# A change to a kernel

A Trainium2 kernel in raw Bass. Each change is traced through the code before it is run; then its result is given, and at the end why.

## The inputs

From the reference program:

~~~python
D_MODEL = 1024
BATCH = 1
SEQ = 512
DEPTH = 2
GRID_W = 64
CTX_LEN = 256
N_MIXERS = 4
GROUP_W = D_MODEL // N_MIXERS
MIX_W = N_MIXERS * GROUP_W
HEAD_DIM = 64
N_FOURIER = GROUP_W // HEAD_DIM
N_DIFF = GROUP_W // HEAD_DIM
DIFF_QK = HEAD_DIM // 2
DIFF_V = HEAD_DIM
N_NA = GROUP_W // HEAD_DIM
NA_KH_MAX = 8
NA_KW = 16
N_GMLP = GROUP_W // HEAD_DIM
CHUNK = 128
D_FF = 2816
CONV_W = 3
ROPE_BASE = 10000.0
Q_BLOCK = 128
EPS = 1e-6
IN_W = GROUP_W + 3 * GROUP_W + 3 * GROUP_W + 2 * GROUP_W
A_HEADS = 8
A_KV_HEADS = 2
A_HEAD_DIM = 64
A_WIDTH = A_HEADS * A_HEAD_DIM
IDX_HEADS = 8
IDX_DIM = 32
TOPK_MAX = 256
ROPE_THETA = 500000.0
ROPE_FRACTION = 4
SC_WIDTH = 512
SC_CONV = 3
RW_HEADS = 8
RW_HEAD_DIM = 64
RW_WIDTH = RW_HEADS * RW_HEAD_DIM
RW_W_LORA = 64
RW_A_LORA = 64
RW_G_LORA = 128
RW_IN = 3 * RW_WIDTH + RW_W_LORA + RW_A_LORA + RW_G_LORA
RW_GN_EPS = 64e-5
N_BRANCH = 3
BRANCH_WIDTH = 512
FFN_CONV = 3
RMS_EPS = 1e-6
POS_OFFSET_MAX = 4096
N_IN = sum(IN_SIZES)
def setup_inputs(seed=0):
    out = dict(first_inputs(seed))
    for name, value in second_inputs(seed + 1).items():
        if name != "x":
            out[name + "_2"] = value
    return out
def setup_inputs(seed=0):
    import zlib
    import numpy as np
    out = dict(_drawn_inputs(seed))
    spreads = {}
    factors = {'g_mix': 4.42,
     'g_ffn': 3.213,
     'diff_qn': 8.0,
     'diff_kn': 8.0,
     'diff_subln': 19.977,
     'na_qn': 8.0,
     'na_kn': 8.0,
     'na_rpb': 44.782,
     'gmlp_norm': 7.207,
     'gmlp_b': 7.324,
     'ffn_conv_b': 3.436,
     'b_gate_2': 7.65,
     'rw_k_k_2': 197.639,
     'rw_ln_w_2': 40.448,
     'rw_ln_b_2': 36.51,
     'norm_ffn_2': 13.396,
     'norm_final_2': 23.195,
     'norm_mix_2': 2.927,
     'rw_r_k_2': 3.626}
    for name, (base, spread) in spreads.items():
        noise = np.random.default_rng([zlib.crc32(name.encode()), seed]).standard_normal(out[name].shape)
        drawn = base * np.exp(spread * noise) if base else spread * noise
        out[name] = jnp.asarray(drawn.astype(out[name].dtype))
    for name, factor in factors.items():
        out[name] = (out[name] * factor).astype(out[name].dtype)
    return out
~~~

## The kernel

This version passes the check below. Parts that the changes do not touch are left out, as marked.

~~~python
from contextlib import ExitStack
import math
import numpy as np
import concourse.bass as bass
from concourse import mybir
F32 = mybir.dt.float32
F32R = mybir.dt.float32r
I32 = mybir.dt.int32
ALU = mybir.AluOpType
ACT = mybir.ActivationFunctionType
AX = mybir.AxisListType.X
MUL, ADD, SUB, MAXO, MINO = ALU.mult, ALU.add, ALU.subtract, ALU.max, ALU.min
# ... lines 13 to 77 left out
    at, cols = {}, 0
    for k, v in parts.items():
        at[k] = (cols, v.shape[1])
# ... lines 81 to 104 left out
    def up(self, *point):
        self.count += 1
        assert self.value.setdefault(point, self.count) == self.count, point
        return self.sem, 1
    def at(self, *point):
        return self.sem, self.value[point] if Counting.over else self.value.get(point, 0)
# ... lines 111 to 117 left out
    def wait_ge(self, *pairs):
        for sem, value in pairs:
            if self.seen.get(sem.name, 0) < value:
                self.seen[sem.name] = value
                self.e.wait_ge(sem, value)
def program(nc, d):
    ctx = ExitStack()
    with ctx:
# ... lines 126 to 159 left out
        ps = ctx.enter_context(nc.psum_tensor("ps", [P, 8, 512], F32))
# ... lines 161 to 165 left out
        def vc(name, i, n=1):
            a, m = VEC[name]
            assert i + n <= m
            return vec[:, a + i:a + i + n]
        def bank(i):
            return ps[:, i, :]
# ... lines 172 to 204 left out
        sum_mm, mod_mm, lin_mm, stat_mm, rot_mm, qk_mm, turn_mm, pv_mm, loc_mm, sub_mm, fed = (
# ... lines 206 to 208 left out
        silu_a, mod_a, sq_a, norm_a, h_a, pw_a, lin_a, head_a, loc_a, soft_a, wt_a, pv_a, sub_a, whi_a, split_a, ffn_a, rope_a, idx_a, rw_a, gate_a = (
            signal(n) for n in ("silu_a", "mod_a", "sq_a", "norm_a", "h_a", "pw_a", "lin_a", "head_a", "loc_a", "soft_a", "wt_a", "pv_a", "sub_a",
                                "whi_a", "split_a", "ffn_a", "rope_a", "idx_a", "rw_a", "gate_a"))
        mod_v, lam_v, u_v, hs_v, pw_v, lin_v, head_v, rot_v, loc_v, soft_v, wt_v, sub_v, wlo_v, split_v, res_v, ffn_v, rope_v, idx_v, rw_v, gate_v = (
            signal(n) for n in ("mod_v", "lam_v", "u_v", "hs_v", "pw_v", "lin_v", "head_v", "rot_v", "loc_v", "soft_v", "wt_v", "sub_v",
                                "wlo_v", "split_v", "res_v", "ffn_v", "rope_v", "idx_v", "rw_v", "gate_v"))
        silu_g, sq_g, u_g, hs_g, rot_g, qm_g, tb_g, loc_g, wlo_g, split_g, ffn_g, rw_g, gate_g, diag_g = (
# ... lines 216 to 363 left out
        def vector_mix_norm(e, w, l):
# ... lines 365 to 396 left out
            e.tensor_scalar(tiny[:, 87:88], vc("diff_qn", l), -32 ** -0.5, None, MUL).then_inc(*lam_v.up(l, "dq"))
            e.tensor_scalar(tiny[:, 88:89], vc("na_qn", l), -0.125, None, MUL).then_inc(*lam_v.up(l, "nq"))
# ... lines 399 to 407 left out
            e.tensor_scalar(tiny[:, 86:87], vc("diff_subln", l), 1.0 - lam_init, None, MUL).then_inc(*lam_v.up(l, "subl"))
# ... lines 409 to 456 left out
        COL = {"f": 0, "dv": 256, "nv": 512, "gv": 768}
# ... lines 458 to 501 left out
        def scalar_proj_feed(e, w, l, v):
            if v < 18:
# ... lines 504 to 507 left out
                elif l:
                    w.wait_ge(fed.at(0, len(VIEWS[0]) - 1))
# ... lines 510 to 528 left out
        def tensor_project(e, w, l):
# ... lines 530 to 537 left out
            def features(some):
# ... lines 539 to 545 left out
                for some_hs in [hs] if l == 0 else [[h] for h in hs]:
                    for k in range(8):
# ... lines 548 to 550 left out
                        for p, pr, (_, wh, wl) in zip(some, prs, ws):
                            for x, (ww, part) in enumerate(((wh, 0), (wh, 1), (wl, 0))):
                                for h, c, n, _ in some_hs:
                                    mm = e.matmul(pr[:, c:c + n], ww[:, k, :], h[part][:, k, :], start=k == 0 and x == 0, stop=k == 7 and x == 2)
                            if k == 7 and some_hs[-1] is hs[-1]:
                                mm.then_inc(*lin_mm.up(l, p, 0))
            def tokens(p, kind, parts):
                v = first_view(kind)
                for views, some in (((v,), (0, 2)), ((v + 1,), (0, 2)), ((v, v + 1), (4,) if 4 in parts else ())):
                    w.wait_ge(*(x.at(l, y) for y in views for x in (pw_a, pw_v)))
                    for a in some:
                        pr = slot_for(p, a) if views[0] == v else two(turns.index((p, a)) % 2)
                        for t in (a, a + 1):
                            out = pr[:, (t - a) * 512:(t - a) * 512 + 256]
                            for y in views:
                                _, wh, wl = proj_weights(l, y)
                                for k in range(4):
# ... lines 568 to 570 left out
                                    for n, (x, ww) in enumerate(((xh, wh), (xh, wl), (xl, wh))):
                                        mm = e.matmul(out, x, ww[:, k, :], start=kk == 0 and n == 0, stop=kk == 7 and n == 2)
# ... lines 573 to 576 left out
            def unit(p, kind, gi, j, parts):
# ... lines 578 to 587 left out
                sq, pr, ones = tmp1(2 + p % 2), two(2), C("b32" if kind[0] == "d" else "b64")
                w.wait_ge(head_a.at("sq", l, p))
                if p:
                    w.wait_ge(head_a.at("ln", l, max(q for q in range(p) if proj_units(l)[q][0] not in (*COL, "u"))))
                mm = e.matmul(pr[:, 0:512], ones, sq[:, 0:512], start=True, stop=True)
                if n > 512:
                    mm = e.matmul(pr[:, 512:n], ones, sq[:, 512:n], start=True, stop=True)
# ... lines 595 to 603 left out
        def vector_project(e, w, l):
            def unit(p, kind, gi, j, parts):
# ... lines 606 to 612 left out
                gain = {"dq": tiny[:, 87:88], "dk": vc("diff_kn", l), "nq": tiny[:, 88:89], "nk": vc("na_kn", l)}[kind]
# ... lines 614 to 632 left out
        def scalar_project(e, w, l):
            turns = proj_turns(l)
            def unit(p, kind, gi, j, parts):
# ... lines 636 to 654 left out
                sq = tmp1(2 + p % 2)[:, 0:n]
                scalar_proj_feed(e, w, l, first_view(kind, j) + 3)
                w.wait_ge(lin_v.at(l, p))
                before = [q for q in range(p) if q % 2 == p % 2 and proj_units(l)[q][0] not in (*COL, "u")]
                if before:
                    w.wait_ge(head_v.at(l, before[-1]))
                e.activation(sq, PF[:, c, 0:n], ACT.Square).then_inc(*head_a.up("sq", l, p))
# ... lines 662 to 664 left out
                e.activation(sq, two(2)[:, 0:n], ACT.Ln, bias=C("e6")).then_inc(*head_a.up("ln", l, p))
                w.wait_ge(head_a.at("ln", l, p))
                e.activation(sq, sq, ACT.Exp, scale=-0.5).then_inc(*head_a.up("inv", l, p))
# ... lines 668 to 723 left out
        def weights_to(l, u, a):
            jt, sort, hh, qi, kind = att_units(l)[u]
            before = [x for x in range(u) if att_units(l)[x][1] == sort and has_values(l, x)]
            return WT[sort][a if hh is None else hh], [pv_mm.at(l, before[-1])] if before else []
# ... lines 728 to 754 left out
        def beside_plan(l):
            plan = [[] for _ in range(len(att_units(l)) + 8)]
            for j in (2, 3):
                x = last_diff(l, j) + 3
                plan[x].append(("sq", j))
# ... lines 760 to 787 left out
        def tensor_attend(e, w, l):
# ... lines 789 to 822 left out
            def values(u):
# ... lines 824 to 829 left out
                before = values_before(l, u)
                if l == 0:
                    w.wait_ge(*(sub_a.at(l, j, "ln", 1) for j in (2, 3) if last_diff(l, j) + 4 <= u + 2))
                w.wait_ge(rot_v.at(l, unit_of(l, "dk", 1), "sin") if before is None else pv_a.at(l, before))
# ... lines 834 to 854 left out
            def item(it):
# ... lines 856 to 866 left out
                elif it[0] == "sqs":
                    j = it[1]
                    w.wait_ge(sub_a.at(l, j, "sq"))
# ... lines 870 to 908 left out
        def vector_attend(e, w, l):
# ... lines 910 to 947 left out
            def item(it):
# ... lines 949 to 972 left out
                if it[0] == "gm":
# ... lines 974 to 978 left out
                    e.scalar_tensor_tensor(out=u.rearrange("p (a x) -> p a x", a=k), in0=bank(7)[:, 0:n].rearrange("p (a x) -> p a x", a=k),
                                           scalar=vc("gmlp_norm", 2 * l + f), in1=bs, op0=MUL, op1=ADD).then_inc(*loc_v.up(l, *it, "out"))
# ... lines 981 to 1005 left out
        def scalar_attend(e, w, l):
# ... lines 1007 to 1045 left out
            def item(it):
# ... lines 1047 to 1052 left out
                elif it[0] == "sq":
                    j, buf = it[1], sub_buf(l, it[1])
                    w.wait_ge(pv_a.at(l, last_diff(l, j)))
                    e.activation(buf, Y[:, j, 0:buf.shape[1]], ACT.Square).then_inc(*sub_a.up(l, j, "sq"))
# ... lines 1057 to 1144 left out
            return jobs + down(*ch[-1])
        JOBS = [feed_jobs(L) for L in range(4)]
        VIEWS = [[(j, view, job[3]) for j, job in enumerate(jobs) for view in job[2]] for jobs in JOBS]
        F_VALUES, F_CONV, F_LORA, F_PAIR, F_GATE, F_OUT, F_UP = 9, 11, 23, 25, 37, 85, 93
# ... lines 1149 to 1155 stand in the diff
            out = [] if j else [0]
            for x in range(1, len(MOD_PARTS)):
                t = MODS1.index(("part", *MOD_PARTS[x - 1]))
                if (view_of(0, "up", t // 2, t % 2) + 7) // 2 == j:
                    out.append(x)
            return out
        def sync_feed(e, w, L):
            feed_after[L] = ring_state[3, "until"] + ring_state[4, "until"]
            for i in (3, 4):
                ring_state[i, "until"] = [(fed, (L, len(VIEWS[L]) - 1))]
            for j, (src, n, views, _) in enumerate(JOBS[L]):
# ... lines 1167 to 1169 left out
                load(e, w, ("fed", L, j), src, n, until, slots=(0, 1, 2))
# ... lines 1171 to 1176 left out
                if L == 1 and j == first_up(L) // 2 + 6:
                    w.wait_ge(fed.at(L, first_up(L) + 1))
                    e.dma_start(fbuf(L, 6).bitcast(I32), d["pos"].to_broadcast([P, 512])).then_inc(in_pos, 16)
        def sync_line(e, w, L):
            for j, (src, n, views, _) in enumerate(JOBS[L]):
# ... lines 1182 to 1184 left out
                load(e, w, ("fed", L, j), src, n, until, slots=(0, 1))
                if j == 1:
                    w.wait_ge(fed.at(L - 1, len(VIEWS[L - 1]) - 1), res_v.at(L - 1, "ffn", 7, 0))
                    e.dma_start(small[:, 16:1040], d["lora"][L - 2]).then_inc(in_lora, 16)
                if L == 2 and j == VIEWS[L][F_UP][0] + 6:
                    w.wait_ge(fed.at(L, F_UP + 1))
                    e.dma_start(fbuf(L, 6).bitcast(I32), d["pos"].to_broadcast([P, 512])).then_inc(in_pos, 16)
        feed_after = {L: [] for L in range(2)}
        def weights_of(L, n):
            j, view, K = VIEWS[L][n]
            job = JOBS[L][j]
            buf = ring_buf(("fed", L, j), job[1])
# ... lines 1197 to 1203 left out
            return view(buf), *(whole(c)(x[:, 0:K * c]) for x in (wh, wl))
        def scalar_feed(e, w, L, n, *ready):
            if n < len(VIEWS[L]):
                view, wh, _ = weights_of(L, n)
                w.wait_ge(landed(("fed", L, VIEWS[L][n][0])), *ready)
                if n >= 3:
                    w.wait_ge(fed.at(L, n - 3))
                elif L < 2:
                    w.wait_ge(*(s.at(*p) for s, p in feed_after[L]))
                else:
                    last = len(VIEWS[L - 1]) - 1
                    w.wait_ge(fed.at(L - 1, last if L == 2 else last - (last - n) % 3))
                e.activation(wh, view, ACT.Copy).then_inc(*whi_a.up(L, n))
        def vector_feed(e, w, L, n):
            if n < len(VIEWS[L]) and low_by_vector(L, n):
                view, wh, wl = weights_of(L, n)
                w.wait_ge(landed(("fed", L, VIEWS[L][n][0])), whi_a.at(L, n))
                e.tensor_tensor(wl, view, wh.bitcast(F32), SUB).then_inc(*wlo_v.up(L, n))
        def gpsimd_feed(e, w, L, n):
            if n < len(VIEWS[L]) and not low_by_vector(L, n):
                view, wh, wl = weights_of(L, n)
                w.wait_ge(landed(("fed", L, VIEWS[L][n][0])), whi_a.at(L, n))
# ... lines 1226 to 1236 left out
        def tensor_fed(e, w, L, n, out, pieces, ready, order=None):
            _, wh, wl = weights_of(L, n)
            K = VIEWS[L][n][2]
            w.wait_ge(whi_a.at(L, n), low_ready(L, n))
            for at, k in enumerate(order or range(K)):
                w.wait_ge(*ready(k))
                for p, (ww, part) in enumerate(((wh, 0), (wh, 1), (wl, 0))):
                    for piece in pieces(k):
                        h, c = piece[part], piece[2]
                        mm = e.matmul(out[:, c:c + h.shape[1]], ww[:, k, :], h, start=at == 0 and p == 0, stop=at == K - 1 and p == 2)
            mm.then_inc(*fed.up(L, n))
        def tensor_fed_two(e, w, L, n, outs, pieces, high_ready, low_ready_, order=None):
# ... lines 1249 to 1251 left out
            def products(k, j, ww, part):
                for piece in pieces(k):
                    h, c = piece[part], piece[2]
                    mm = e.matmul(outs[j][:, c:c + h.shape[1]], ww[:, k, :], h, start=k == order[0] and ww is ws[j][0] and part == 0,
                                  stop=k == order[-1] and ww is ws[j][1])
                return mm
            for k in order:
# ... lines 1259 to 1262 left out
                for j in range(2):
# ... lines 1264 to 1266 left out
                    if k == order[-1]:
                        mm.then_inc(*fed.up(L, n + j))
# ... lines 1269 to 1313 left out
        def vector_out(e, w, l):
# ... lines 1315 to 1322 left out
            for jj in range(8):
                vector_feed(e, w, l, jj + 3)
                for i, (x, c, m, s) in enumerate(segs_of(l)):
                    w.wait_ge(fed.at(l, jj))
# ... lines 1327 to 1347 left out
        def vector_ffn_norm(e, w, L):
# ... lines 1349 to 1352 left out
            def plain(k):
                for i, (X, c, m, s) in enumerate(segs_of(L)):
# ... lines 1355 to 1357 left out
                    e.scalar_tensor_tensor(out=f_plain(L, k)[:, c:c + m], in0=X[:, k, :], scalar=GF[:, k, s:s + 1] if L < 2 else
                                           vc("norm_ffn_2", 8 * (L - 2) + k), in1=f_root(L, i)[:, 0:m], op0=MUL,
# ... lines 1360 to 1399 left out
        def ffn_turns(L):
            out = []
            for what, x, _ in ffn_steps(L):
                out += [("down", x, jj) for jj in range(8)] if what == "down" else [("up", x, 0), ("up", x, 1)] if L == 0 else [("up", x, 0)]
            return out
        def ffn_psum(L, what, x, y):
            if what == "up" and L:
                return two(TURN[L]["up", x, 0] % 3)[:, 512 * y:512 * y + 512]
            return two(TURN[L][what, x, y] % 3)[:, 0:width(L)]
        def ffn_taken(L, what, x, y):
            if what == "up":
# ... lines 1411 to 1413 left out
        def view_of(L, what, x, y):
            return next(n for a, b, n in ffn_steps(L) if (a, b) == (what, x)) + y
# ... lines 1416 to 1420 left out
        def act_free(L, i):
# ... lines 1422 to 1425 left out
            return [fed.at(L, view_of(L, "down", c, 7))]
# ... lines 1427 to 1432 left out
        MOD_LATER = [(0, i) for i in range(MODS_LATER, 24, 2)] + [(1, i) for i in range(0, 24, 2)]
# ... lines 1434 to 1439 left out
        def tensor_mods1(e, w):
            def do(x, l, i):
# ... lines 1442 to 1444 left out
                if i % 2 == 0:
                    before = MOD_LATER.index((l, i)) - 1
                    w.wait_ge(mod_v.at(*MOD_LATER[before]) if before >= 0 else norm_a.at("inv", (0, "ffn"), 1))
# ... lines 1448 to 1460 left out
        def tensor_ffn(e, w, L, beside):
            FHn, FLn = f_tiles(L)
            turns, ch = ffn_turns(L), chunks_of(width(L))
            def free(what, x, y):
                t = TURN[L][what, x, y]
                w.wait_ge(ffn_taken(L, *turns[t - 3]) if t >= 3 else res_v.at(L, "out", 7, len(segs_of(L)) - 1))
            for what, x, n in ffn_steps(L):
                if what == "up":
# ... lines 1469 to 1474 left out
                        tensor_fed_two(e, w, L, n, [ffn_psum(L, "up", 0, j) for j in range(2)], pieces, lambda k: f_high(L, k),
                                       lambda k: f_low(L, k))
# ... lines 1477 to 1482 left out
                        tensor_fed(e, w, L, n + j, ffn_psum(L, "up", x, j), pieces, lambda k: [])
# ... lines 1484 to 1500 left out
        def conv_cols(L, ch, a):
            return vc("ffn_conv" if L < 2 else "ffn_conv_2", 132 * (L % 2) + 44 * a + ch)
        def scalar_ffn(e, w, L, beside):
            N = width(L)
            tag, segs = next_norm(L)
            table(e, SILU)
            for what, x, n in ffn_steps(L):
                if what == "down":
# ... lines 1509 to 1513 left out
                for j in range(2):
# ... lines 1515 to 1518 left out
                    w.wait_ge(fed.at(L, n + j), (in_vec, 16))
                    if x >= 3:
                        w.wait_ge(ffn_v.at(L, "low", x - 3), ffn_g.at(L, x - 3))
                    if L < 2:
                        e.activation(z, ffn_psum(L, "up", x, j), ACT.Identity, scale=conv_cols(L, ch, 1),
                                     bias=vc("ffn_conv_b", 44 * L + ch)).then_inc(*ffn_a.up(L, "tap", x, j))
# ... lines 1525 to 1535 left out
        def vector_ffn(e, w, L, beside):
            N = width(L)
            for what, x, n in ffn_steps(L):
                if what == "down":
                    lastc = x == len(chunks_of(N)) - 1
                    for jj in range(8):
                        vector_feed(e, w, L, n + jj + 3)
                        pr = ffn_psum(L, "down", x, jj)
                        for i, (X, c, m, s) in enumerate(segs_of(L)):
                            w.wait_ge(fed.at(L, n + jj))
# ... lines 1546 to 1575 left out
        def gpsimd_ffn(e, w, L):
            N = width(L)
            tag, segs = next_norm(L)
            for what, x, n in ffn_steps(L):
                if what == "down":
# ... lines 1581 to 1652 left out
        def scalar_mix_norm2(e, w, L):
            F = L
            for n in range(2):
                scalar_feed(e, w, F, n)
# ... lines 1657 to 1660 left out
            for n in range(2, 13):
                scalar_feed(e, w, F, n)
        def vector_mix_norm2(e, w, L):
            F = L
            for n in range(2):
                vector_feed(e, w, F, n)
            w.wait_ge(norm_a.at("inv", (L, "mix"), 0), (in_vec, 16))
            for k in range(9):
                if k < 8:
                    e.scalar_tensor_tensor(out=h2_low(k)[0], in0=XL[:, k, :], scalar=vc("norm_mix_2", 8 * (L - 2) + k), in1=tmp2(13),
# ... lines 1671 to 1674 left out
            vector_feed(e, w, F, 2)
# ... lines 1676 to 1679 left out
        def tensor_turned(e, w, L):
            F = L
            def unit(p, x, rot, co, si):
                if p == 0:
                    w.wait_ge(res_v.at(L - 1, "ffn", 7, 0))
                    tensor_fed_two(e, w, F, 0, [bank(0), bank(1)], h2_pieces, lambda k: h2_split(L, k)[0:1], lambda k: h2_split(L, k)[1:])
                elif p > 1:
                    w.wait_ge(lin_v.at(L, p - 2))
                    tensor_fed(e, w, F, p, bank(p % 2), h2_pieces, lambda k: h2_split(L, k))
# ... lines 1689 to 1694 left out
            def values():
                pr = two(2)
                ws = [weights_of(F, F_VALUES + y) for y in range(2)]
                for y in range(2):
                    w.wait_ge(whi_a.at(F, F_VALUES + y), low_ready(F, F_VALUES + y))
                for t in range(4):
                    for k in range(8):
# ... lines 1702 to 1704 left out
                        for n, (x, ww) in enumerate(((xh, wh), (xh, wl), (xl, wh))):
                            mm = e.matmul(pr[:, t * 256:t * 256 + 256], x, ww[:, k % 4, :], start=k == 0 and n == 0, stop=k == 7 and n == 2)
                        if t == 3 and k % 4 == 3:
                            mm.then_inc(*fed.up(F, F_VALUES + y))
# ... lines 1709 to 1711 left out
        def vector_turned(e, w, L):
            F = L
            def unit(p, x, rot, co, si):
                w.wait_ge(fed.at(F, p))
# ... lines 1716 to 1719 left out
                vector_feed(e, w, F, p + 3)
# ... lines 1721 to 1727 left out
            def values():
                pr3 = two(2).rearrange("p (j c) -> p j c", j=4)
                vector_feed(e, w, F, 12)
                w.wait_ge(fed.at(F, F_VALUES + 1))
# ... lines 1732 to 1796 left out
        def tensor_attend2(e, w, L):
            def index(qi, j):
                n = 128 * (qi + 1)
                w.wait_ge(rot_v.at(L, P_QI + j, "out"), rot_v.at(L, P_KI, "out"))
                before = 2 * (qi - 1) + j - 1
                w.wait_ge(*([idx_a.at(L, "relu", before // 2 + 1, 4 * (before % 2) + r) for r in range(4)] if before >= 0 else
# ... lines 1803 to 1814 left out
            def conv_half(y):
# ... lines 1816 to 1821 left out
                for k in range(4 * h, 4 * h + 4):
                    for i, (ww, t) in enumerate(((wh, PXH[:, k, :]), (wh, h2_low(k)[1]), (wl, PXH[:, k, :]))):
                        mm = e.matmul(bank(6), ww[:, k, :], t, start=k == 0 and i == 0, stop=k == 7 and i == 2)
                if h:
                    mm.then_inc(*fed.up(L, n))
# ... lines 1827 to 1868 left out
        def scalar_attend2(e, w, L):
# ... lines 1870 to 1885 left out
            for s, (sc, acc, _, halves, _, _) in enumerate(PLAN2):
# ... lines 1887 to 1903 left out
                for y in halves:
                    if y % 2:
                        x = y // 2
                        ft, nm = conv_of(x)
                        w.wait_ge(fed.at(L, F_CONV + x))
# ... lines 1909 to 1915 left out
        def vector_attend2(e, w, L):
# ... lines 1917 to 1954 left out
            def taps(ft):
                cu, u = conv_bufs(ft)
                tap = [vc("sc_conv_2", 12 * (L - 2) + 4 * a + ft) for a in range(3)]
# ... lines 1958 to 2009 left out
        def attended(L):
            return [pv_a.at(L, len(ATT2) - 1), qm_g.at(L, "yb", 3)]
# ... lines 2012 to 2015 left out
        R, KF, VV, KN, AA, LL, GT = (cells(512 * i) for i in range(7))
        GG, BON = [cells(512 * i) for i in (7, 8)], [cells(512 * i) for i in (9, 10)]
        at, bt, kt, rt = (cells(512 * i) for i in range(11, 15))
# ... lines 2019 to 2035 left out
        FRONT_BANK = {"w": 6, "a": 7, "k": 6, "r": 7, "sq": 6, "bon": 7, "v": 6, "g": 6}
# ... lines 2037 to 2041 left out
        def back_banks():
            at_, last, turn = {}, {}, 0
            for again in range(2):
                turn = 0
                for name, n in BACK:
                    turn += n == 2 and turn % 2
                    b = turn % 6
                    at_[name] = (b, sorted({last.get(b + i, (0, "")) for i in range(n)}, key=str))
                    for i in range(n):
                        last[b + i] = (again, name)
# ... lines 2052 to 2059 stand in the diff
        def split_ps(name):
            b = BACK_BANK[name][0]
            return ps[:, b:b + 2, 0:256].rearrange("p x (t c) -> p t x c", t=4)
        def back_taken(L, pp, name):
            if name[0] in ("X", "S") or name[:3] == "tok" or name == "W1":
                return [rw_a.at(L, pp, *name) if name[0] == "X" else rw_v.at(L, pp, *name) if name[0] == "S" else rw_a.at(L, pp, name)]
            if name == "MN":
                return [rw_a.at(L, pp, "M"), rw_v.at(L, pp, "N")]
            if name in ("mean", "var"):
                if pp == 0:
                    return back_free(L, 0, name)
                return [rw_a.at(L, pp - 1, "ln") if name == "var" else rw_v.at(L, pp - 1, "yd")]
            last = {"AT": "TTM0", "DP": "P", "Y": "y0", "YS": "yT"}
            return [rw_v.at(L, pp, *name) if name[0] == "T" and name != "TM" else rw_v.at(L, pp, last[name] if name in last else name)]
# ... lines 2074 to 2080 stand in the diff
                return back_free(L, pp + 1, name) if pp < 3 else [rw_v.at(L, pp, "yT")]
            def out(name):
                return back_ps(name) if pp < 3 else bank(0 if name == "mean" else 2)
            w.wait_ge(*free("mean"), rw_v.at(L, pp, "yT"))
# ... lines 2085 to 2100 left out
        def vector_finish(e, w, L, pp):
# ... lines 2102 to 2109 left out
            e.tensor_scalar(TYT, TYT, vc("rw_ln_w_2", f), vc("rw_ln_b_2", f), MUL, ADD).then_inc(*rw_v.up(L, pp, "yl"))
# ... lines 2111 to 2126 left out
        def pair_view(pp, what):
            return F_PAIR + 3 * pp + "krv".index(what)
        def tensor_rwkv(e, w, L):
            F = L
            w.wait_ge(*attended(L))
            for j in range(2):
                tensor_fed(e, w, F, F_LORA + j, bank(6 + j), h2_pieces, lambda k: h2_split(L, k))
            lora = small[:, 16:1040]
            def quarter(q, pp, what):
                n = pair_view(pp, what)
                _, wh, wl = weights_of(F, n)
# ... lines 2138 to 2163 stand in the diff
                        yield 1
                yield 1
                w.wait_ge(rw_v.at(L, pp, "sq"))
                for q in range(4):
                    quarter(q, pp, "v")
# ... lines 2169 to 2171 left out
                w.wait_ge(rw_v.at(L, pp, "R"), rw_v.at(L, pp, "bon"))
                e.matmul(front_bank("bon"), C("b64"), BON[pp % 2], start=True, stop=True).then_inc(*rw_mm.up(L, pp, "bon"))
                yield 1
                w.wait_ge(rw_v.at(L, pp, "V"), rw_a.at(L, "sig"))
                e.matmul(front_bank("g"), lora[:, 512 + c:512 + c + 128], LG, start=True, stop=True).then_inc(*rw_mm.up(L, pp, "g"))
            def back(pp):
# ... lines 2178 to 2187 left out
                at_, bt_, kt_, rt_ = (rw_v.at(L, pp, x) for x in ("at", "bt", "kt", "rt"))
                gram("TM", at, bt, at_, bt_)
                gram("AT", bt, at)
                for name, src, ready in (("tok0", at, at_), ("tok1", bt, bt_), ("tok2", kt, kt_), ("tok3", VV, rw_v.at(L, pp, "V"))):
# ... lines 2192 to 2196 left out
                gram("AK", kt, at, kt_)
                yield 1
                fin = tensor_finish(e, w, L, pp - 1) if pp else iter(())
                for lv in range(1, 6):
                    for h in range(2):
                        pr = back_ps(("X", lv, h))
                        w.wait_ge(*back_free(L, pp, ("X", lv, h)), rw_g.at(L, pp, "off", lv) if lv > 1 else rw_v.at(L, pp, "off1"),
                                  rw_v.at(L, pp, "T", lv - 1, h) if lv > 1 else rw_g.at(L, pp, "TM"))
# ... lines 2205 to 2230 left out
                    if lv == 1:
                        gram("RB", bt, rt, rt_)
                        gram("RK", kt, rt)
# ... lines 2234 to 2260 left out
                        mm = e.matmul(back_ps(("S", c))[rows(hh), 0:64], DT[rows(hh), c, :], EG[rows(hh), c - 1, :], start=True, stop=True)
# ... lines 2262 to 2279 left out
        def scalar_rwkv(e, w, L):
            l = L - 2
            def shifted(name, dst, src, f, *ready):
                w.wait_ge(*ready, rw_v.at(L, "omu"))
                e.activation(dst, src, ACT.Copy, scale=omu[:, f:f + 1]).then_inc(*rw_a.up(*name))
            F = L
            table(e, SIGMOID)
            scalar_feed(e, w, F, F_PAIR)
            shifted((L, "lw"), LW, bank(6), 12, fed.at(L, F_LORA))
            shifted((L, "lg"), LG, bank(7), 13, fed.at(L, F_LORA + 1))
            w.wait_ge(rw_v.at(L, "lw"))
            e.activation(LW[0:64, :], LW[0:64, :], ACT.Tanh).then_inc(*rw_a.up(L, "tanh"))
            w.wait_ge(rw_v.at(L, "lg"))
# ... lines 2293 to 2301 stand in the diff
                e.activation(AA, front_bank("a"), ACT.Sigmoid, bias=vc("rw_a0_2", 4 * l + pp)).then_inc(*rw_a.up(L, pp, "AA"))
                table(e, LOG_EXP)
                yield 1
                yield 1
                w.wait_ge(rw_v.at(L, pp, "lp"))
                e.activation(TLP, TLP, ACT.Exp, scale=-W0).then_inc(*rw_a.up(L, pp, "gp"))
                w.wait_ge(rw_v.at(L, pp, "L"), *([rw_v.at(L, pp - 1, "kt")] if pp else []))
# ... lines 2309 to 2322 stand in the diff
                w.wait_ge(rw_v.at(L, pp, "sq"))
                e.activation(TSQ, TSQ, ACT.Ln).then_inc(*rw_a.up(L, pp, "lnsq"))
                w.wait_ge(rw_a.at(L, pp, "lnsq"))
                e.activation(TSQ, TSQ, ACT.Exp, scale=-0.5).then_inc(*rw_a.up(L, pp, "isq"))
# ... lines 2327 to 2329 left out
                shifted((L, pp, "V"), VV, front_bank("v"), 8 + pp, fed.at(L, pair_view(pp, "v")),
                        *([rw_mm.at(L, pp - 1, "tok3"), rw_v.at(L, pp - 1, "bonus")] if pp else []))
                scalar_feed(e, w, F, pair_view(pp + 1, "v"))
# ... lines 2333 to 2360 left out
        def vector_rwkv(e, w, L):
            l = L - 2
            def mine(*point):
                w.wait_ge(rw_v.at(*point))
            e.tensor_scalar(omu, vc("rw_mu_2", 14 * l, 14), -1.0, 1.0, MUL, ADD).then_inc(*rw_v.up(L, "omu"))
            e.tensor_scalar(oka, vc("rw_k_a_2", 4 * l, 4), -1.0, 1.0, MUL, ADD).then_inc(*rw_v.up(L, "oka"))
            def shifted(name, dst, src, f):
                w.wait_ge(rw_a.at(*name))
                e.scalar_tensor_tensor(out=dst[:, 1:], in0=src[:, :-1], scalar=vc("rw_mu_2", 14 * l + f), in1=dst[:, 1:], op0=MUL,
# ... lines 2370 to 2376 stand in the diff
                    w.wait_ge(rw_a.at(L, pp - 1, "GT"), rw_a.at(L, pp - 1, "gi"))
                e.tensor_tensor_scan(LL, C("reset"), TLW, 0.0, MUL, ADD).then_inc(*rw_v.up(L, pp, "L"))
                mine(L, pp, "L")
                if pp:
                    w.wait_ge(rw_v.at(L, pp - 1, "at"))
                e.tensor_tensor(TLP, LL, TLW, SUB).then_inc(*rw_v.up(L, pp, "lp"))
                yield 1
                w.wait_ge(rw_a.at(L, pp, "AA"), rw_v.at(L, "oka"))
                e.tensor_scalar(TU, AA, vc("rw_k_a_2", 4 * l + pp), oka[:, pp:pp + 1], MUL, ADD).then_inc(*rw_v.up(L, pp, "u"))
# ... lines 2386 to 2396 stand in the diff
                yield 1
                yield 1
# ... lines 2399 to 2405 stand in the diff
                mine(L, pp, "kk")
                w.wait_ge(rw_a.at(L, pp, "gp"), *([rw_mm.at(L, pp - 1, "RK")] if pp else []))
                e.scalar_tensor_tensor(out=at, in0=KN, scalar=-1.0, in1=TLP, op0=MUL, op1=MUL).then_inc(*rw_v.up(L, pp, "at"))
                yield 1
                mine(L, pp, "R")
                e.scalar_tensor_tensor(out=BON[pp % 2], in0=R, scalar=vc("rw_r_k_2", 4 * l + pp), in1=KF, op0=MUL, op1=MUL).then_inc(*rw_v.up(L, pp, "bon"))
                e.tensor_tensor(bt, KN, AA, MUL).then_inc(*rw_v.up(L, pp, "b"))
                mine(L, pp, "b")
# ... lines 2414 to 2416 left out
                e.tensor_tensor(kt, KF, TGI, MUL).then_inc(*rw_v.up(L, pp, "kt"))
                yield 1
                shifted((L, pp, "V"), VV, front_bank("v"), 8 + pp)
                yield 1
                w.wait_ge(rw_mm.at(L, pp, "bon"))
                mine(L, pp, "V")
                e.scalar_tensor_tensor(out=BON[pp % 2], in0=front_bank("bon"), scalar=64.0, in1=VV, op0=MUL, op1=MUL).then_inc(*rw_v.up(L, pp, "bonus"))
                yield 1
                w.wait_ge(rw_mm.at(L, pp, "g"))
                e.tensor_copy(GG[pp % 2], front_bank("g")).then_inc(*rw_v.up(L, pp, "G"))
            def back(pp):
# ... lines 2428 to 2435 left out
                mine(L, pp, "TTM0")
# ... lines 2437 to 2439 left out
                e.tensor_tensor(rt, R, GT, MUL).then_inc(*rw_v.up(L, pp, "rt"))
                yield 1
                fin = vector_finish(e, w, L, pp - 1) if pp else iter(())
                for lv in range(1, 6):
                    next(fin, None)
                    yield 1
                    for h in range(2):
                        hf, pr = slice(4 * h, 4 * h + 4), back_ps(("T", lv, h))
                        w.wait_ge(rw_mm.at(L, pp, "T", lv, h))
                        mine(*((L, pp, "T", lv - 1, h) if lv > 1 else (L, pp, "TTM")))
# ... lines 2450 to 2466 left out
                w.wait_ge(rw_mm.at(L, pp, "E"), rw_g.at(L, pp, "off", 5))
# ... lines 2468 to 2472 left out
                for c in range(1, 7):
                    w.wait_ge(rw_mm.at(L, pp, "S", c))
                    mine(L, pp, "E")
                    e.scalar_tensor_tensor(out=EG[:, c, :], in0=back_ps(("S", c))[:, 0:64], scalar=GT[:, c * 64 + 63:c * 64 + 64], in1=EG[:, c, :],
                                           op0=MUL, op1=ADD).then_inc(*rw_v.up(L, pp, "S", c))
# ... lines 2478 to 2481 left out
                mine(L, pp, "y0")
                e.tensor_tensor(TYT[:, 64:512], TYT[:, 64:512], back_ps("YS")[:, 64:512], ADD).then_inc(*rw_v.up(L, pp, "yT"))
            interleaved(front, back)
        def gpsimd_rwkv(e, w, L):
            F = L
            for n in range(3):
                gpsimd_feed(e, w, F, F_PAIR + n)
            def front(pp):
                for _ in range(5):
                    yield 1
                gpsimd_feed(e, w, F, pair_view(pp + 1, "k"))
                w.wait_ge(rw_v.at(L, pp, "KN"), *([rw_v.at(L, pp - 1, "kk")] if pp else []))
                e.tensor_tensor(TSQ, KN, KN, MUL).then_inc(*rw_g.up(L, pp, "sq"))
                for _ in range(4):
                    yield 1
                gpsimd_feed(e, w, F, pair_view(pp + 1, "r"))
                for _ in range(4):
                    yield 1
                gpsimd_feed(e, w, F, pair_view(pp + 1, "v"))
            def back(pp):
                w.wait_ge(rw_v.at(L, pp, "TM"))
                e.tensor_tensor(TM, TM, many("id2"), ADD).then_inc(*rw_g.up(L, pp, "TM"))
                w.wait_ge(rw_v.at(L, pp, "AT"))
                for lv in range(2, 6):
                    e.tensor_tensor(OFF[:, lv - 1, :, :], AT, many(f"u{lv}"), MUL).then_inc(*rw_g.up(L, pp, "off", lv))
# ... lines 2507 to 2518 left out
        def mix_view(*which):
            return F_GATE + MIXED.index(which)
# ... lines 2521 to 2552 left out
        def b_free(L, g):
            return [rwkv_over(L), fed.at(L, mix_view("up", 0, 7))] if g == 2 else [back_over(L)]
        def splits_at(which):
            return {("gate", 0, 6): 0, ("gate", 1, 4): 1, ("gate", 2, 4): 2}.get(which)
        def tensor_gates0(e, w, L):
            for c in GATES0[0:BESIDE]:
# ... lines 2559 to 2561 left out
                for q in range(4):
                    for k in (2 * q, 2 * q + 1):
                        for x, (ww, h) in enumerate(((wh, PXH[:, k, :]), (wh, h2_low(k)[1]), (wl, PXH[:, k, :]))):
                            mm = e.matmul(bank(gate_bank(0, c)), ww[:, k, :], h, start=k == 0 and x == 0, stop=k == 7 and x == 2)
                    if q == 3:
                        mm.then_inc(*fed.up(L, n))
                    yield 1
        def scalar_gate(e, w, L, g, c):
            w.wait_ge(fed.at(L, mix_view("gate", g, c)), *gate_free(L, g, c))
            e.activation(gate_to(g, c), bank(gate_bank(g, c)), ACT.Sigmoid,
                         bias=vc("b_gate_2", 24 * (L - 2) + 8 * g + c)).then_inc(*gate_a.up(L, "sig", g, c))
# ... lines 2573 to 2584 left out
        def tensor_mix(e, w, L):
# ... lines 2586 to 2597 left out
            for jj in range(8):
                w.wait_ge(res_v.at(L, "out", jj - 3, 0) if jj >= 3 else rwkv_over(L))
                if jj == 0:
                    tensor_fed_two(e, w, L, F_OUT, [two(j)[:, 0:512] for j in range(2)], lambda k: [(MH[:, k, :], ML[:, k, :], 0)],
                                   lambda k: [gate_a.at(L, "mh", k)], lambda k: [gate_g.at(L, "ml", k)])
                elif jj > 1:
                    tensor_fed(e, w, L, F_OUT + jj, two(jj % 3)[:, 0:512], lambda k: [(MH[:, k, :], ML[:, k, :], 0)], lambda k: [])
# ... lines 2605 to 2607 left out
        def scalar_mix(e, w, L):
            def high(c):
                w.wait_ge(gate_g.at(L, "add", 2, c), fed.at(L, mix_view("up", 1, 7)))
# ... lines 2611 to 2629 left out
            for jj in range(8):
                scalar_feed(e, w, L, F_OUT + jj + 3)
                scalar_squares(e, w, (L, "ffn"), jj, segs_of(L), gate_buf, 11, res_v.at(L, "out", jj, 0))
        def vector_mix(e, w, L):
            fin = vector_finish(e, w, L, 3)
            for which in MIXED[BESIDE:]:
# ... lines 2636 to 2647 left out
                if x == "up":
                    u = gate_to(g, c)
                    w.wait_ge(gate_a.at(L, "sig", g, c), fed.at(L, mix_view("up", g, c)))
                    e.tensor_tensor(u, u, bank(up_bank(g, c)), MUL).then_inc(*gate_v.up(L, "up", g, c))
            for jj in range(8):
                vector_feed(e, w, L, F_OUT + jj + 3)
                w.wait_ge(fed.at(L, F_OUT + jj))
                e.tensor_tensor(XL[:, jj, :], XL[:, jj, :], two(jj % 3)[:, 0:512], ADD).then_inc(*res_v.up(L, "out", jj, 0))
        def gpsimd_mix(e, w, L):
# ... lines 2657 to 2675 left out
            for jj in range(8):
                gpsimd_feed(e, w, L, F_OUT + jj + 3)
# ... lines 2678 to 2706 left out
        def vector_program(e):
# ... lines 2708 to 2724 left out
            vector_norm2(e, w, (4, "out"), final_root(0), lambda k: vc("norm_final_2", k))
# ... lines 2726 to 2784 left out
def arrange(x):
# ... lines 2786 to 2789 left out
    def tiles(w, n):
        K, N = w.shape
        return np.ascontiguousarray(w.reshape(K // P, P, N // n, n).transpose(2, 1, 0, 3)).reshape(N // n, P, -1)
# ... lines 2793 to 2810 left out
    for n_ in ("ffn_conv", "ffn_conv_b", "norm_mix_2", "b_gate_2", "sc_conv_2", "rw_mu_2", "rw_w0_2", "rw_a0_2", "rw_k_k_2",
# ... lines 2812 to 2862 left out
~~~

## The check

Each version is built for the chip and then run in the instruction-level simulator with its race detector on. The run must end, and the outputs must be finite and agree with the reference within bounds. A version can fail by a data race, a semaphore race, a deadlock, NaN or inf, wrong values, a read of memory that it has not written, or a refusal by the build. The simulator fills memory that was never written with NaN and refuses most reads of bytes that still belong to an earlier tile.

## Change 1, to the kernel above

~~~diff
--- before.py
+++ after.py
@@ -1149,7 +1149,7 @@
         def low_by_vector(L, n):
             if L < 2:
                 return n < 3 or n % 3 == 0
-            return n < 13 or n >= F_GATE + 8 and n % 3 == 0 or F_OUT - 8 <= n < F_OUT
+            return n < 13 or n >= F_GATE + 8 and n % 3 == 0 or F_OUT - 8 <= n < F_OUT + 2
         def low_ready(L, n):
             return (wlo_v if low_by_vector(L, n) else wlo_g).at(L, n)
         def mods1_after(j):
@@ -2052,8 +2052,8 @@
                     turn += n
             return {name: (b, [(again - 1, x) for again, x in before]) for name, (b, before) in at_.items()}
         BACK_BANK = back_banks()
-        def front_bank(name):
-            return bank(FRONT_BANK[name])
+        def front_bank(name, pp=1):
+            return bank({"k": 4, "r": 5}[name]) if pp == 0 and name in ("k", "r") else bank(FRONT_BANK[name])
         def back_ps(name, n=1):
             b = BACK_BANK[name][0]
             return ps[:, b:b + n, :].rearrange("p b c -> p (b c)")
@@ -2074,7 +2074,7 @@
         def back_free(L, pp, name):
             out = []
             for before, x in BACK_BANK[name][1]:
-                out += back_taken(L, pp + before, x) if pp + before >= 0 else attended(L)
+                out += back_taken(L, pp + before, x) if pp + before >= 0 else [*attended(L), rw_v.at(L, 0, "K"), rw_v.at(L, 0, "R")]
             return out
         def tensor_finish(e, w, L, pp):
             def free(name):
@@ -2138,26 +2138,30 @@
                 w.wait_ge(whi_a.at(F, n), low_ready(F, n))
                 for k in (2 * q, 2 * q + 1):
                     for x, (ww, h) in enumerate(((wh, PXH[:, k, :]), (wh, h2_low(k)[1]), (wl, PXH[:, k, :]))):
-                        mm = e.matmul(front_bank(what), ww[:, k, :], h, start=k == 0 and x == 0, stop=k == 7 and x == 2)
+                        mm = e.matmul(front_bank(what, pp), ww[:, k, :], h, start=k == 0 and x == 0, stop=k == 7 and x == 2)
                 if q == 3:
                     mm.then_inc(*fed.up(F, n))
             def front(pp):
                 c = pp * 128
+                if pp == 0:
+                    for q in range(4):
+                        quarter(q, 0, "k")
                 w.wait_ge(rw_v.at(L, pp - 1, "G") if pp else rw_v.at(L, "lw"), (in_lora, 16 * (L - 1)), rw_a.at(L, "tanh"))
                 e.matmul(front_bank("w"), lora[0:64, c:c + 128], LW[0:64, :], start=True, stop=True).then_inc(*rw_mm.up(L, pp, "w"))
                 w.wait_ge(rw_v.at(L, pp - 1, "bonus") if pp else rw_v.at(L, "lg"))
                 e.matmul(front_bank("a"), lora[64:128, c:c + 128], LW[64:128, :], start=True, stop=True).then_inc(*rw_mm.up(L, pp, "a"))
                 yield 1
-                w.wait_ge(rw_a.at(L, pp, "lw"))
-                for q in range(4):
+                for q in range(4) if pp else ():
+                    w.wait_ge(rw_a.at(L, pp, "lw"))
                     quarter(q, pp, "k")
                     if q < 3:
                         yield 1
                 yield 1
-                w.wait_ge(rw_a.at(L, pp, "AA"))
+                if pp:
+                    w.wait_ge(rw_a.at(L, pp, "AA"))
                 for q in range(4):
                     quarter(q, pp, "r")
-                    if q == 2:
+                    if q == 2 + (pp == 0):
                         w.wait_ge(rw_v.at(L, pp, "K"), rw_g.at(L, pp, "sq"))
                         e.matmul(front_bank("sq"), C("b64"), TSQ, start=True, stop=True).then_inc(*rw_mm.up(L, pp, "sq"))
                     if q < 3:
@@ -2293,9 +2297,15 @@
             e.activation(LG, LG, ACT.Sigmoid).then_inc(*rw_a.up(L, "sig"))
             for n in (1, 2):
                 scalar_feed(e, w, F, F_PAIR + n)
+            def keys(pp):
+                shifted((L, pp, "K"), KF, front_bank("k", pp), 4 + pp, fed.at(L, pair_view(pp, "k")),
+                        *([rw_v.at(L, pp - 1, "bon"), rw_v.at(L, pp - 1, "kt")] if pp else []))
+                scalar_feed(e, w, F, pair_view(pp + 1, "k"))
             def front(pp):
                 if pp:
                     table(e, SIGMOID)
+                else:
+                    keys(0)
                 w.wait_ge(rw_mm.at(L, pp, "w"), *([rw_v.at(L, pp - 1, "lp")] if pp else []))
                 e.activation(TLW, front_bank("w"), ACT.Sigmoid, bias=vc("rw_w0_2", 4 * l + pp)).then_inc(*rw_a.up(L, pp, "lw"))
                 w.wait_ge(rw_mm.at(L, pp, "a"), *([rw_v.at(L, pp - 1, "bt")] if pp else []))
@@ -2309,14 +2319,13 @@
                 e.activation(TGI, LL, ACT.Exp, scale=W0).then_inc(*rw_a.up(L, pp, "gi"))
                 yield 1
                 yield 1
-                shifted((L, pp, "K"), KF, front_bank("k"), 4 + pp, fed.at(L, pair_view(pp, "k")),
-                        *([rw_v.at(L, pp - 1, "bon"), rw_v.at(L, pp - 1, "kt")] if pp else []))
-                scalar_feed(e, w, F, pair_view(pp + 1, "k"))
-                yield 1
-                yield 1
-                yield 1
-                yield 1
-                shifted((L, pp, "R"), R, front_bank("r"), pp, fed.at(L, pair_view(pp, "r")),
+                if pp:
+                    keys(pp)
+                yield 1
+                yield 1
+                yield 1
+                yield 1
+                shifted((L, pp, "R"), R, front_bank("r", pp), pp, fed.at(L, pair_view(pp, "r")),
                         *([rw_v.at(L, pp - 1, "bon"), rw_v.at(L, pp - 1, "rt")] if pp else []))
                 scalar_feed(e, w, F, pair_view(pp + 1, "r"))
                 yield 1
@@ -2370,7 +2379,15 @@
                                        op1=ADD).then_inc(*rw_v.up(*name))
             shifted((L, "lw"), LW, bank(6), 12)
             shifted((L, "lg"), LG, bank(7), 13)
+            def keys(pp):
+                shifted((L, pp, "K"), KF, front_bank("k", pp), 4 + pp)
+                mine(L, pp, "K")
+                if pp:
+                    w.wait_ge(rw_g.at(L, pp - 1, "sq"))
+                e.tensor_scalar(KN, KF, vc("rw_k_k_2", 4 * l + pp), None, MUL).then_inc(*rw_v.up(L, pp, "KN"))
             def front(pp):
+                if pp == 0:
+                    keys(0)
                 yield 1
                 w.wait_ge(rw_a.at(L, pp, "lw"))
                 if pp:
@@ -2386,11 +2403,8 @@
                 yield 1
                 yield 1
                 yield 1
-                shifted((L, pp, "K"), KF, front_bank("k"), 4 + pp)
-                mine(L, pp, "K")
                 if pp:
-                    w.wait_ge(rw_g.at(L, pp - 1, "sq"))
-                e.tensor_scalar(KN, KF, vc("rw_k_k_2", 4 * l + pp), None, MUL).then_inc(*rw_v.up(L, pp, "KN"))
+                    keys(pp)
                 yield 1
                 mine(L, pp, "u")
                 e.tensor_tensor(KF, KF, TU, MUL).then_inc(*rw_v.up(L, pp, "kf"))
@@ -2399,7 +2413,7 @@
                 w.wait_ge(rw_mm.at(L, pp, "sq"))
                 e.tensor_scalar(TSQ, front_bank("sq"), 64.0, 1e-24, MUL, MAXO).then_inc(*rw_v.up(L, pp, "sq"))
                 yield 1
-                shifted((L, pp, "R"), R, front_bank("r"), pp)
+                shifted((L, pp, "R"), R, front_bank("r", pp), pp)
                 yield 1
                 w.wait_ge(rw_a.at(L, pp, "isq"))
                 e.tensor_tensor(KN, KN, TSQ, MUL).then_inc(*rw_v.up(L, pp, "kk"))
~~~

### Trace

1. The hunks, in order.
- H1 `low_by_vector`: for L ≥ 2 the range `F_OUT - 8 <= n < F_OUT` grows to `F_OUT + 2`, views 77..86. It touches `wlo_v`, `wlo_g` and `wl`.
- H2 `front_bank(name, pp=1)`: "k" goes to PSUM bank 4 and "r" to bank 5 for pp 0 only.
- H3 `back_free`: adds `rw_v (L,0,"K")` and `(L,0,"R")` where `pp + before < 0`.
- H4 `quarter` passes pp; tensor `front(0)` runs the k quarters first, drops the waits on `rw_a "lw"` and `"AA"`, and moves the "sq" matmul from q 2 to q 3.
- H5, H6 scalar: K copy and `scalar_feed` become `keys`, first in `front(0)`; R reads `front_bank("r", pp)`.
- H7 to H9 vector: K shift and KN become `keys`, first in `front(0)`; R reads the new bank.

2. H1. F_OUT is 85 and F_GATE + 8 is 45. 85 % 3 = 1 and 86 % 3 = 2, so both views were GpSimd's and become VectorE's. Is `vector_feed` called for them? The printed loop `vector_feed(e, w, L, F_OUT + jj + 3)` covers 88..95 only. Views 85..87 belong to lines 2636 to 2647, which are left out. View 87 (87 % 3 = 0) was already vector-fed, as were 77..84, so a vector call reaching 87 exists; whether it passes through 85 and 86 is not printed. `low_ready` and both feeds use the one predicate, so the wait follows the producer. `vector_feed` waits on `landed` and `whi_a.at(L, n)` before writing `wl`.

3. H2 defaults. `front_bank("w")`, "a", "sq", "bon", "v", "g" keep pp=1 and the old banks. `quarter(q, 0, "v")` gives bank 6, since "v" is not in `("k", "r")`. Writer and both readers of k and r pass pp, so the three engines agree on banks 4 and 5. A bank is [128, 512] fp32, the same shape as before.

4. Are banks 4 and 5 free when `front(0)` writes them? At L = 2 and L = 3, `tensor_rwkv` opens with `w.wait_ge(*attended(L))`. The passing `back_free` used `attended(L)` as the freeing point for the first user of each bank `turn % 6`, banks 0..5, so it covers the attention readers. The k quarters follow that wait on the TensorE queue. Each group opens with `start=k == 0 and x == 0` in its own bank.

5. Does `back(0)` overwrite banks 4 or 5 early? In `back_banks`, the first user of a bank in pass `again` = 1 finds `last` = (0, name), which becomes `before` = -1. For pp 0 that takes the new branch, which waits on vector K and R. Vector `shifted` waits on `rw_a.at(*name)` first, so both readers are done. Later users of the bank in `back(0)` wait on `back_taken`, which chains from that first user. Can these waits deadlock? `back(0)` already waits on "at", after K, and "tok3" waits on "V", after R in vector order. "bt" also follows `mine(L, pp, "R")`. The `gram` body and `interleaved` are left out. `tensor_finish` for pp < 3 uses `back_free(L, pp + 1, ...)`, after `back(0)`; for pp 3 it uses banks 0 and 2.

6. Dropped waits, pp 0. `rw_a "lw"` protected bank 6 between the scalar read of "w" and the k write; k is now in bank 4. The next writer of bank 6 is the "sq" matmul, which waits on `rw_v (L,0,"K")` and `rw_g (L,0,"sq")`. Formerly K implied "lw": vector K waited on scalar K, which stood after TLW and after `fed`. Now K comes before TLW on both engines, and `rw_g "sq"` waits only on `rw_v "KN"`, also in `keys(0)`. Neither implies `rw_a (L,0,"lw")`.

7. Is there another path from the TLW read of bank 6 to the "sq" write? Before "sq", TensorE waits in `quarter` on `whi_a.at(F, n)` and `low_ready(F, n)` for n = `pair_view(0,"r")` = 26. `whi_a` 26 comes from `for n in (1, 2): scalar_feed(e, w, F, F_PAIR + n)`, before `front(0)`, so before TLW. `low_ready` 26 is `wlo_g` (26 ≥ 13, below 45), from the opening `gpsimd_feed` loop, which for view 26 waits on `landed` and `whi_a` 26. GpSimd's "sq" is preceded by `gpsimd_feed(e, w, F, pair_view(pp + 1, "k"))`, n = 28, which waits on `whi_a.at(L, 28)`. In the passing code that scalar feed came after TLW. In the new code `scalar_feed(e, w, F, pair_view(pp + 1, "k"))` sits inside `keys(0)`, ahead of `w.wait_ge(rw_mm.at(L, pp, "w") ...)` and the TLW activation. That path is gone too.

8. Remaining TensorE waits in `front(0)` before "sq": `whi_a` 25 and `low_ready` 25 of the k quarters, `rw_v "lw"`, `in_lora`, `rw_a "tanh"`, `rw_v "lg"`, all before TLW. `if pp: w.wait_ge(rw_a.at(L, pp, "AA"))` is skipped at pp 0, and that wait would have implied TLW. `back(0)` depends on results after "sq", so it cannot stand earlier on the queue. The gate generator `tensor_gates0` and `interleaved` are left out; no printed line shows them adding an order here. So the ScalarE read `e.activation(TLW, front_bank("w"), ...)` of bank 6 and the matmul `e.matmul(front_bank("sq"), C("b64"), TSQ, start=True, ...)` into bank 6 are unordered by the printed lines. The Trainium skill, "PSUM — Partial Sum Buffer", states that a TensorE write and a ScalarE read of one bank × quadrant at once collide, and that guards go by bank. In time the 24 r matmuls usually hide the overlap, but no semaphore does. This is a write-after-read race at L = 2, pp 0.

9. Bank 7, pp 0. The "a" result is read by AA; the next writer is "bon", waiting on `rw_v (L,0,"R")`. Vector R follows `w.wait_ge(rw_a.at(L, pp, "AA"), ...)` on the vector queue, and scalar R follows AA. That wait closes it.

10. Early writes of KF, KN and TSQ. Scalar `keys(0)` waits on `fed.at(L, 25)`, which follows `attended(L)`, so attention users of the cells are done. KN waits on `mine(L, pp, "K")`. `KF * TU` waits on `mine "u"`; vector `seen` has passed K already. The increment "u" is later than "KN" on the same semaphore. TSQ is written by GpSimd after KN, as before.

11. Feed order. Scalar feed 28 waits on `fed` 25, just seen. `fed` rises 23, 24, 25, 26 in TensorE order, unchanged. TensorE k needs `whi_a` 25, issued first in `scalar_rwkv`, so no cycle forms. Scalar K runs under the sigmoid table with `ACT.Copy`; the Trainium skill, "ScalarE: Activation LUTs", states that copy is in every table set.

12. pp 1..3. The "lw" wait now repeats per q, filtered by `seen`; banks 6 and 7, "AA" wait and "sq" at q 2 are as before. pp 1's "w" waits on "G" of pp 0. For pp 0 three yields vanish on TensorE, and each engine's order stays acyclic by step 11.

13. Weighing. H1 rests on unprinted lines and shows no printed fault. Banks 4 and 5 are closed by `attended(L)` and H3. The unordered bank 6 pair of step 8 holds on every schedule as a missing order, and is met at L = 2, before views 85 and 86. The forecast is a data race reported on PSUM bank 6.

Verdict before the run: it fails with a data race (chance of passing: 14 in 100).

### Result

The version failed with a data race.

~~~text
PsumBankConflict: PSUM bank conflict (core 0): PE WRITE(ps) and the earlier Activation READ(ps) both use PSUM bank 6, partitions 0-31, and nothing orders them: the earlier instruction is Activation instruction #1101 and engine PE is only synchronized with Activation instructions through #1100.
Prior Instruction I-32755 : ACT Activation wait:S[s_rw_mm]>=1 out=[dt.float32@HC_set:[[2048, 128], [1, 512]]] in=[dt.float32@ps_set+3072:[[4096, 128], [1, 512]], dt.float32@vec_set+610:[[954, 128], [1, 1]], 1, 0] func=ActivationFunctionType.Sigmoid  update:S[s_rw_a]++1
Current Instruction I-13103 :  PE Matmult wait:S[s_rw_g]>=1 out=[dt.float32@ps_set+3072:[[4096, 128], [1, 512]]] in=[dt.float32@HC_set+512:[[2048, 128], [1, 512]], dt.float32@cst_set+259:[[3532, 128], [1, 128]]] start_tensor_calc=True stop_tensor_calc=True tile_size=(128, 128) tile_position=(0, 0)  update:S[s_rw_mm]++1
~~~

## Trying a fix

Steps 6 to 8 found this fault: Activation instruction #1101 is the TLW sigmoid reading bank 6, and PE's I-13103 is the pp 0 "sq" matmul, synchronized only through #1100. The "sq" wait needs `rw_a.at(L, pp, "lw")`, leaving the early k and r quarters free.

~~~diff
--- before.py
+++ after.py
@@ -2163,5 +2163,5 @@
                     quarter(q, pp, "r")
                     if q == 2 + (pp == 0):
-                        w.wait_ge(rw_v.at(L, pp, "K"), rw_g.at(L, pp, "sq"))
+                        w.wait_ge(rw_v.at(L, pp, "K"), rw_g.at(L, pp, "sq"), rw_a.at(L, pp, "lw"))
                         e.matmul(front_bank("sq"), C("b64"), TSQ, start=True, stop=True).then_inc(*rw_mm.up(L, pp, "sq"))
                     if q < 3:
~~~

The sigmoid's own increment now orders its bank 6 read before the "sq" write. It needs only the "w" matmul, which stands earlier on TensorE, so no cycle forms; at pp 1 to 3 the value is already seen. Bank 7 stays closed by AA through vector R. The remaining risk is a hidden fault: `vector_feed` for views 85 and 86, or buffers that the left-out lines alias. Chance of passing: 80 in 100.

The patched version passed the check.

The run confirms that the added wait cures the fault for the simulator; the patched version was not run on a chip. It names the exact reader, so no order is surplus, and gives up only overlap of "sq" with TLW. The forecast's "It needs only the "w" matmul" is too narrow: in-order ScalarE first passes `keys(0)`, with `fed` 25 and view 28 landed. GpSimd's "sq" already required both, so no cycle follows. The feeds of views 85 and 86, left out, were not tested alone.

## Why change 1 failed

The rule comes from the message and from the Trainium skill, "PSUM — Partial Sum Buffer": two engines on one bank × quadrant need a semaphore between them. In the kernel before the change, TensorE's waits on `rw_a` "lw" before the k quarters and on "AA" before the r quarters protected the pair.

On a chip. The fault is exposed there too: that page states an overlap raises `PSUM_COLLISION` and mostly gives colliding reads wrong data. Whether they overlap in time there is not run.

The trace in hindsight. The forecast was right, and steps 6 to 8 decided the case. Steps 2 and 5 rested on left-out lines (the feeds of views 85 and 86, `gram`, `interleaved`); the patched version keeps those hunks and passes, which settles both doubts for the simulator. Step 8's doubt that `interleaved` or `tensor_gates0` might add an order is settled by the message: none did. Its remark that "the 24 r matmuls usually hide the overlap" was a guess about timing, not run; the count 4 × 2 × 3 = 24 holds.

To carry over. When a producer moves to another PSUM bank and its waits are dropped for one trip, find the next writer of the old bank and check that its remaining waits still lead back to the old bank's last reader after the blocks were reordered.
